# A change to a kernel

A Trainium2 kernel in Tile for eight cores. Each change is traced through the code before it is run; then its result is given, and at the end why.

## The inputs

From the reference program:

~~~python
D_MODEL = 2048
BATCH = 1
SEQ = 256
DEPTH = 2
N_META = 16
D_MIX = 2 * D_MODEL
EPS = 1e-6
POOL_WIDTH = D_MIX // 4
POOL_WINDOWS = (2, 4, 8, 16)
POOL_GROUP = POOL_WIDTH // 4
SSD_WIDTH = D_MIX // 2
SSD_HEADDIM = 64
SSD_HEADS = SSD_WIDTH // SSD_HEADDIM
SSD_GROUPS = 4
SSD_STATE = 128
SSD_CONV = 4
SSD_CHUNK = 128
SSD_CONV_DIM = SSD_WIDTH + 2 * SSD_GROUPS * SSD_STATE
ATTN_WIDTH = D_MIX // 4
ATTN_HEADDIM = 128
ATTN_HEADS = ATTN_WIDTH // ATTN_HEADDIM
ATTN_KV_HEADS = 2
IDX_HEADS = 16
IDX_HEADDIM = 64
INDEX_TOPK = 256
Q_BLOCK = 128
ROPE_THETA = 500000.0
ROPE_FRACTION = 4
SPLIT_SIZES = (POOL_WIDTH, POOL_WIDTH,
               SSD_WIDTH, SSD_CONV_DIM, SSD_HEADS,
               ATTN_HEADS * ATTN_HEADDIM,
               ATTN_KV_HEADS * ATTN_HEADDIM,
               ATTN_KV_HEADS * ATTN_HEADDIM,
               ATTN_WIDTH,
               IDX_HEADS * IDX_HEADDIM, IDX_HEADDIM, IDX_HEADS)
D_IN = sum(SPLIT_SIZES)
def setup_float32(seed: int = 0) -> dict:
    key = jax.random.key(0)
    ks = jax.random.split(key, 14)
    f = jnp.float32
    x = jax.random.normal(ks[0], (BATCH, SEQ, D_MODEL), f)
    meta_tokens = jax.random.normal(ks[1], (N_META, D_MODEL), f)
    pre_norm_w = 1.0 + 0.1 * jax.random.normal(ks[2], (DEPTH, D_MODEL), f)
    post_norm_w = 1.0 + 0.1 * jax.random.normal(ks[3], (DEPTH, D_MODEL), f)
    w_in = jax.random.normal(ks[4], (DEPTH, D_MODEL, D_IN), f) * D_MODEL ** -0.5
    pool_w = jax.random.normal(ks[5], (DEPTH, len(POOL_WINDOWS), POOL_GROUP, POOL_GROUP), f) * POOL_GROUP ** -0.5
    pool_scale = 1.0 + 0.1 * jax.random.normal(ks[6], (DEPTH, POOL_WIDTH), f)
    conv_w = jax.random.normal(ks[7], (DEPTH, SSD_CONV, SSD_CONV_DIM), f) * SSD_CONV ** -0.5
    conv_b = 0.01 * jax.random.normal(ks[8], (DEPTH, SSD_CONV_DIM), f)
    dt0 = jnp.exp(jax.random.uniform(ks[9], (DEPTH, SSD_HEADS), f)
                  * (math.log(0.1) - math.log(0.001)) + math.log(0.001))
    dt_bias = dt0 + jnp.log(-jnp.expm1(-dt0))
    a_log = jnp.log(jax.random.uniform(ks[10], (DEPTH, SSD_HEADS), f, minval=1.0, maxval=16.0))
    d_skip = 1.0 + 0.1 * jax.random.normal(ks[11], (DEPTH, SSD_HEADS), f)
    ssd_norm_w = 1.0 + 0.1 * jax.random.normal(ks[12], (DEPTH, SSD_WIDTH), f)
    w_out = jax.random.normal(ks[13], (DEPTH, D_MIX, D_MODEL), f) * D_MIX ** -0.5
    return {'x': x, 'meta_tokens': meta_tokens, 'pre_norm_w': pre_norm_w, 'post_norm_w': post_norm_w,
            'w_in': w_in, 'pool_w': pool_w, 'pool_scale': pool_scale, 'conv_w': conv_w, 'conv_b': conv_b,
            'dt_bias': dt_bias, 'a_log': a_log, 'd_skip': d_skip, 'ssd_norm_w': ssd_norm_w, 'w_out': w_out}
def setup_float32(seed=0):
    import zlib
    import numpy as np
    out = dict(_drawn_inputs(seed))
    spreads = {}
    factors = {'conv_b': 4.119}
    for name, (base, spread) in spreads.items():
        noise = np.random.default_rng([zlib.crc32(name.encode()), seed]).standard_normal(out[name].shape)
        drawn = base * np.exp(spread * noise) if base else spread * noise
        out[name] = __import__('jax').numpy.asarray(drawn.astype(out[name].dtype))
    for name, factor in factors.items():
        out[name] = (out[name] * factor).astype(out[name].dtype)
    return out
def setup_inputs():
    return {k: jnp.asarray(v).astype(jnp.bfloat16) for k, v in setup_float32(0).items()}
~~~

## The kernel

This version passes the check below. Parts that the changes do not touch are left out, as marked.

~~~python
import math
import numpy as np
import ml_dtypes
from concourse import mybir, bass
BF = mybir.dt.bfloat16
F32 = mybir.dt.float32
AF = mybir.ActivationFunctionType
OP = mybir.AluOpType
AX = mybir.AxisListType
G8 = [list(range(8))]
T = 272
TT = [(0, 128), (128, 128), (256, 16)]
D = 2048
NK = 16
# ... lines 15 to 27 left out
def _consts():
    t = np.arange(T)
    ident = np.eye(128, dtype=np.float32)
    ones = np.ones((128, 128), np.float32)
    pq = np.zeros((128, 128), np.float32)
# ... lines 33 to 35 left out
    pi = np.zeros((128, 128), np.float32)
# ... lines 37 to 40 left out
    dk = np.zeros((128, 128), np.float32)
    pk = np.zeros((128, 128), np.float32)
    for i in range(64):
        dk[i, i] = dk[i, 64 + i] = 1.0
    pk[:64, :64] = pi[:64, :64]
    pk[:64, 64:] = pi[:64, :64]
    delta = np.zeros((128, 34), np.float32)
# ... lines 48 to 50 left out
    U = _pad_rows((t[:, None] <= t[None, :]).astype(np.float32)).reshape(128, -1)
    TRI = _pad_rows((t[:, None] > t[None, :]).astype(np.float32)).reshape(128, -1)
# ... lines 53 to 57 left out
    cb = np.concatenate([ones, pq, pi, dk, pk, delta, U, TRI, gm], axis=1)
# ... lines 59 to 64 left out
    def rope(rot, d, reps):
        half = rot // 2
        inv = np.power(np.float32(500000.0), -(np.arange(half, dtype=np.float32) * 2.0 / rot)).astype(np.float32)
        ang = t.astype(np.float32)[None, :] * inv[:, None]
        c = np.ones((d, T), np.float32)
        s = np.zeros((d, T), np.float32)
        c[:half] = np.cos(ang)
        c[half:rot] = np.cos(ang)
        s[:half] = np.sin(ang)
        s[half:rot] = np.sin(ang)
        return np.tile(c, (reps, 1)), np.tile(s, (reps, 1))
    cq, sq = rope(32, 128, 1)
# ... lines 77 to 96 left out
def kernel(tc, ins, outs):
# ... lines 98 to 108 left out
    vp = nc.vector.partition_id()
    gp = nc.gpsimd.partition_id()
    import contextlib
    es = contextlib.ExitStack()
    with es:
# ... lines 114 to 120 left out
        def ps_mm(shape, dt=F32, name="pmm"):
            return psA.tile(shape, dt, name=name, tag="mm")
        def ps_ix(shape, dt=F32, name="pix"):
            return psI.tile(shape, dt, name=name, tag="ix")
        def ps_cv(shape, dt=F32, name="pcv"):
            return psC.tile(shape, dt, name=name, tag="cv")
        def ps_at(shape, dt=F32, name="pat"):
            return psT.tile(shape, dt, name=name, tag="at")
        act_last = [None]
        def aord(i):
            if act_last[0] is not None:
                tc.add_manual_dep(i.ins, act_last[0].ins.name,
                                  mybir.DependencyInfo(mybir.DependencyClass.NoSync, mybir.DependencyReason.DATA), reason="actset")
            act_last[0] = i
            return i
        def lnexp_set():
            aord(nc.scalar.preload_act_table_set("natural_log_exp_and_others"))
# ... lines 138 to 158 left out
        cb = cpool.tile([128, cb_np.shape[1]], BF, name="cb")
        def C(n, w=None):
            o, k = off[n]
            return cb[:, o:o + (w or k)]
        ident, ones, identf = idt[:], C("ones"), idtf[:]
# ... lines 164 to 168 left out
        W = [{}, {}]
# ... lines 170 to 181 left out
        def load_small(l):
            t = wpool.tile([128, NK, 128], BF, name=f"w{l}_small", tag="w_small")
            W[l]["small"] = t
            nc.vector.memset(t[:, :, 64:128], 0.0)
            for (dst, src, n) in ((0, 8224 + (qd // 2) * 256 + kvh * 128 + (qd % 2) * 64, 64),
                                  (64, 7168 + sp * 4, 4), (96, 10784 + sp * 8, 8), (104, 10848 + sp * 2, 2)):
                wdma(t[:, :, dst:dst + n], WIN[l][:, :, bass.ds(src, n)], depth=8 if l == 0 else 2)
        P = [{}, {}]
        def load_params(l):
# ... lines 191 to 196 left out
            for i, nm in enumerate(("a_log", "dt_bias", "d_skip")):
                q.dma_start(out=ab[:, 4 * i:4 * i + 4], in_=ins[nm][l:l + 1, bass.ds(gp * 4, 4)].broadcast_to([128, 4]))
# ... lines 199 to 202 left out
            for i, src in enumerate((gp * 256, gp * 256 + 128, bcsrc)):
                q.dma_start(out=pr[32 + 4 * i:36 + 4 * i, :], in_=ins["conv_w"][l][:, bass.ds(src, 128)])
            q.dma_start(out=pr[44:46, :], in_=ins["conv_b"][l, bass.ds(gp * 256, 256)].rearrange("(m p) -> m p", p=128))
            q.dma_start(out=pr[46:47, :], in_=ins["conv_b"][l:l + 1, bass.ds(bcsrc, 128)])
            q.dma_start(out=pr[47:48, :], in_=ins["pool_scale"][l:l + 1, bass.ds(gp * 128, 128)])
            q.dma_start(out=pr[48:50, :], in_=ins["ssd_norm_w"][l, bass.ds(gp * 256, 256)].rearrange("(m p) -> m p", p=128))
        def prep_params(l):
            d = P[l]
            pt = ps_cv([128, 50], BF, name="ppar")
            nc.tensor.transpose(pt[:], d["rows"][:], ident[:50, :50])
            c = cpool.tile([128, 52], F32, name=f"p{l}_cols")
            nc.vector.tensor_copy(c[:, 0:50], pt[:])
            for i in range(2):
                for hh in range(2):
                    nc.vector.tensor_copy(c[hh * 64:hh * 64 + 64, 50 + i:51 + i], d["ab"][hh * 64:hh * 64 + 64, 8 + 2 * i + hh:9 + 2 * i + hh])
            d["prew"], d["postw"] = c[:, 0:16], c[:, 16:32]
            d["cw"] = [[c[:, 32 + 4 * i + k:33 + 4 * i + k] for k in range(4)] + [c[:, 44 + i:45 + i]] for i in range(3)]
            d["sc"] = [c[:, 47 + i:48 + i] for i in range(5)]
            dg = cpool.tile([128, 3, 4, 128], BF, name=f"diag{l}", tag="diag")
            for i in (2, 0, 1):
                for k in range(4):
                    nc.gpsimd.tensor_scalar(out=dg[:, i, k, :], in0=ident, scalar1=d["cw"][i][k], scalar2=None, op0=OP.mult)
            d["diag"] = dg
        def load_rest(l):
            t = wpool.tile([128, 2, 128], BF, name=f"w{l}_pw")
            nc.sync.dma_start(out=t[:], in_=ins["pool_w"][l].rearrange("g c d -> (g c) d")[bass.ds(grp * 256, 256), bass.ds(par * 128, 128)].rearrange("(k p) d -> p k d", p=128))
            W[l]["pw"] = t
            t = wpool.tile([128, 4, D], BF, name=f"w{l}_out", tag=f"w_out{l}")
            W[l]["out"] = t
            wdma(t[:, 0, :], w_out[l][bass.ds(sp * 128, 128), :], depth=3 if l == 0 else 2)
            wdma(t[:, 1, :], w_out[l][bass.ds(sp * 256 + 1024, 128), :], depth=3 if l == 0 else 2)
            wdma(t[:, 2, :], w_out[l][bass.ds(sp * 256 + 1152, 128), :], depth=3 if l == 0 else 2)
            wdma(t[:, 3, :], w_out[l][bass.ds(sp * 128 + 3072, 128), :], depth=3 if l == 0 else 2)
# ... lines 236 to 238 left out
        for l in range(2):
            load_small(l)
            load_params(l)
            load_w(l, "iq", [(0, sp * 128 + 9760, 128)], 128)
            if l == 0:
                wdma(cf[:], cf_d[:, :])
                wdma(cb[:], cb_d[:, :])
            load_w(l, "bc", [(0, par * 512 + grp * 128 + 6144, 128)], 128)
            load_w(l, "pv", [(0, sp * 128, 128)], 128)
            if l == 0:
                wdma(pcb[:], pcb_d[bass.ds(sp * 128, 128), :])
                wdma(pcf[:], pcf_d[bass.ds(sp * 128, 128), :])
            load_w(l, "x", [(0, sp * 256 + 4096, 256)], 256)
            load_w(l, "aq", [(0, sp * 128 + 7200, 128)], 128)
            load_w(l, "z", [(0, sp * 256 + 2048, 256)], 256)
            load_w(l, "pg", [(0, sp * 128 + 1024, 128)], 128)
# ... lines 255 to 260 stand in the diff
        nc.vector.tensor_copy(prewf[:], ppw[:])
        uT = xpool.tile([128, NK, T], BF, name="uT", tag="u")
        ss0 = xpool.tile([128, 3], F32, name="ss0")
        rs0 = xpool.tile([128, 3], F32, name="rs0")
        junk = xpool.tile([128, D], BF, name="junk")
        for m in range(NK):
            pt = ps_mm([128, T], BF, name="ptx")
            for i, (t0, n) in enumerate(TT):
                nc.tensor.transpose(pt[:, t0:t0 + n], xt[i][:n, m * 128:(m + 1) * 128], ident[:n, :n])
            nc.vector.tensor_scalar(out=uT[:, m, :], in0=pt[:], scalar1=prewf[:, m:m + 1], scalar2=None, op0=OP.mult)
        for i, (t0, n) in enumerate(TT):
            aord(nc.scalar.activation(junk[:n, :], xt[i][:n, :], AF.Square, accum_out=ss0[:n, i:i + 1]))
        for i, (t0, n) in enumerate(TT):
            aord(nc.scalar.activation(rs0[:n, i:i + 1], ss0[:n, i:i + 1], AF.Ln, bias=epst[:n], scale=1.0 / D))
            aord(nc.scalar.activation(rs0[:n, i:i + 1], rs0[:n, i:i + 1], AF.Exp, scale=-0.5))
        rsr = xpool.tile([128, 8, 34], F32, name="rsr0", tag="rsr")
        prr = ps_cv([128, T], name="prr")
        for i, (t0, n) in enumerate(TT):
            dr = xpool.tile([128, 128], F32, name=f"dr{i}")
            nc.vector.tensor_scalar(out=dr[:n, :n], in0=identf[:n, :n], scalar1=rs0[:n, i:i + 1], scalar2=None, op0=OP.mult)
            nc.tensor.matmul(prr[:, t0:t0 + n], lhsT=onesf[:n, :], rhs=dr[:n, :n], start=True, stop=True)
        nc.vector.tensor_copy(rsr[:].rearrange("p r f -> p (r f)"), prr[:])
        hT = cpool.tile([128, NK, 34], F32, name="hT")
        def own_residual():
            for hf in range(2):
                ph = ps_cv([128, 8, 34], name="ph")
                for m8 in range(8):
                    m = hf * 8 + m8
                    for i, (t0, n) in enumerate(TT):
# ... lines 290 to 296 stand in the diff
                urhs = lambda k: u_all[k // 8][:, :, (k % 8) * 34:(k % 8 + 1) * 34]
# ... lines 298 to 353 stand in the diff
            dtr = wt([128, 3, 4], F32, "dtr")
            nc.vector.tensor_tensor(out=dtr[:], in0=pdt[:], in1=p["ab"][:, 4:8].unsqueeze(1).broadcast_to([128, 3, 4]), op=OP.add)
            dab = wt([128, 3, 4], F32, "dab")
            aord(nc.scalar.activation(dab[:], dtr[:], AF.Abs))
            aord(nc.scalar.activation(dab[:], dab[:], AF.Exp, scale=-1.0))
            aord(nc.scalar.activation(dab[:], dab[:], AF.Ln, bias=1.0))
            dt = wt([128, 3, 4], F32, "dt")
            nc.vector.scalar_tensor_tensor(out=dt[:], in0=dtr[:], scalar=0.0, in1=dab[:], op0=OP.max, op1=OP.add)
            Aex = wt([128, 4], F32, "Aex")
# ... lines 363 to 372 stand in the diff
                    nc.vector.tensor_scalar(out=lh[:n, i, 0:w], in0=TRI[:n, i, 0:w], scalar1=da[:n, i, h:h + 1], scalar2=None, op0=OP.mult)
                pd = ps_cv([128, 432], name="pd")
# ... lines 375 to 379 left out
                nc.tensor.matmul(pd[:16, 416:432], lhsT=lh[:16, 2, 256:272], rhs=U[:16, 2, 256:272], start=True, stop=True)
                E = wt([128, 432], BF, f"E{h}")
# ... lines 382 to 397 stand in the diff
                    m = nr * 34
                    pr = ps_ix([128, T], name="pr")
                    nc.tensor.matmul(pr[:m, :], lhsT=qi_r[h2 * 64:(h2 + 1) * 64, r0:r0 + nr, :].rearrange("p r f -> p (r f)"), rhs=ki2[h2 * 64:(h2 + 1) * 64, :], start=True, stop=True)
                    rw = wt([128, T], BF, f"rw{h2}{c}")
                    if (h2 + c) % 2:
# ... lines 403 to 411 stand in the diff
            work = [wt([34, T], F32, f"work{i}") for i in range(2)]
            nc.vector.tensor_tensor(out=work[0][:], in0=psc[:], in1=pcf[:34, :T], op=OP.add)
# ... lines 414 to 418 left out
            selb = wt([34, T], F32, "selb")
            nc.vector.tensor_scalar(out=selb[:], in0=work[0][:], scalar1=-2.0e38, scalar2=NEG, op0=OP.is_gt, op1=OP.mult)
# ... lines 421 to 479 stand in the diff
            gps = ps_cv([128, 432], name="gps")
            nc.tensor.matmul(gps[:, 0:272], lhsT=Bt[:, 0:128], rhs=Ct, start=True, stop=True)
# ... lines 482 to 484 left out
            nc.vector.tensor_tensor(out=gmk[:, 0:416], in0=gps[:, 0:416], in1=C("gm")[:, 0:416], op=OP.mult)
            nc.vector.tensor_tensor(out=gmk[:16, 416:432], in0=gps[:16, 416:432], in1=C("gm")[:16, 416:432], op=OP.mult)
            Ms = []
            for h in range(4):
                M = wt([128, 432], BF, f"M{h}")
# ... lines 490 to 536 stand in the diff
                pyd = ps_cv([128, T], name="pyd")
                for hh in range(2):
# ... lines 539 to 541 left out
                    c0 = h * 64
                    nc.tensor.matmul(o, lhsT=xdt[:, 0, c0:c0 + 64], rhs=M[:, 0:272], start=True, stop=False)
                    nc.tensor.matmul(o[:, 128:272], lhsT=xdt[:, 1, c0:c0 + 64], rhs=M[:, 272:416], start=False, stop=False)
                    nc.tensor.matmul(o[:, 256:272], lhsT=xdt[:16, 2, c0:c0 + 64], rhs=M[:16, 416:432], start=False, stop=True)
# ... lines 546 to 551 stand in the diff
            ssr = wt([1, T], F32, "ssr")
            nc.vector.tensor_copy(ssr[:], pss[:])
            ss_all = wt([8, T], F32, "ss_all")
            with tc.collective(replica_groups=G8, shared_outs=[ss_all[:]], sems=1, stream="b") as cc:
# ... lines 556 to 561 stand in the diff
            aord(nc.scalar.activation(rsg[:], prs[:], AF.Ln, bias=epst[:], scale=1.0 / 512))
            aord(nc.scalar.activation(rsg[:], rsg[:], AF.Exp, scale=-0.5))
            for i in range(2):
# ... lines 565 to 573 stand in the diff
                    nc.tensor.matmul(pl[:qn, k0:k0 + kn], lhsT=maskT[:kn, kt, q0:q0 + qn], rhs=ident[:kn, :kn], start=False, stop=kt == qt)
                st = wt([128, 4], F32, f"st{qt}")
                nc.vector.tensor_reduce(out=st[:qn, 0:1], in_=pl[:qn, :kend], axis=AX.X, op=OP.max)
                nc.vector.tensor_scalar(out=st[:qn, 1:2], in0=st[:qn, 0:1], scalar1=-scale, scalar2=None, op0=OP.mult)
                Pt = wt([128, T], BF, f"Pt{qt}")
# ... lines 579 to 589 stand in the diff
            nc.vector.tensor_tensor(out=mix[:, 3, :], in0=po[:], in1=ags[:], op=OP.mult)
            osb_t = wt([128, 4, 8, 136], BF, "osb_t")
# ... lines 592 to 597 stand in the diff
                    po_ = ps_mm([128, T], name="pout")
                    for k in range(4):
                        nc.tensor.matmul(po_[:], lhsT=Wl["out"][:, k, m * 128:(m + 1) * 128], rhs=mix[:, k, :], start=k == 0, stop=k == 3)
                    dst = osb_t[:, pc, :, m4 * 34:(m4 + 1) * 34]
                    src = po_[:].rearrange("p (s f) -> p s f", s=8)
                    if m % 2:
                        nc.scalar.copy(dst, src)
                    else:
                        nc.vector.tensor_copy(dst, src)
                with tc.collective(replica_groups=G8, shared_outs=[orv[pc][:]], sems=1, stream="ab"[pc % 2]) as cc:
# ... lines 608 to 620 stand in the diff
                    nc.tensor.matmul(pq_[:], lhsT=ones, rhs=sqt[:, m // 4, (m % 4) * 34:(m % 4 + 1) * 34], start=m == 0, stop=m == 15)
                aord(nc.scalar.activation(r, pq_[:], AF.Ln, bias=epst[:], scale=1.0 / D))
                aord(nc.scalar.activation(r, r, AF.Exp, scale=-0.5))
            r1 = wt([128, 34], F32, "r1")
            token_rs(sq, r1[:])
            def post_add(dst, m0, nm):
                nc.vector.tensor_tensor(out=t1[:, m0:m0 + nm, :], in0=t1[:, m0:m0 + nm, :], in1=r1[:].unsqueeze(1).broadcast_to([128, nm, 34]), op=OP.mult)
                nc.vector.tensor_tensor(out=dst, in0=hT[:, m0:m0 + nm, :], in1=t1[:, m0:m0 + nm, :], op=OP.add)
            if l == 0:
                prep_params(1)
                ub = wt([128, 2, 8, 34], BF, "ub")
                sq2 = wt([128, 4, 136], BF, "sq2")
                u_all = [xpool.tile([128, 8, 272], BF, name=f"u_all{i}", tag=("junk", "u")[i]) for i in range(2)]
# ... lines 634 to 639 stand in the diff
                        inc = cc.remote_dma_broadcast_einops(u_all[h][:], ub[:, h].rearrange("p m f -> p (m f)"), remote_sem=rc, repeat="R p f -> S p R f")
# ... lines 641 to 646 stand in the diff
                    inc = cc.remote_dma_broadcast_einops(rsr[:], r2[:], remote_sem=rc, repeat="R p f -> S p R f")
                    cc.wait_inc(rc, inc, acquire=[rsr[:]])
            else:
# ... lines 650 to 653 left out
                for a in range(4):
                    post_add(hb[:, a * 4:a * 4 + 4, :], a * 4, 4)
                    pf = ps_ix([34, 512], BF, name="pf")
                    for b in range(4):
                        nc.tensor.transpose(pf[:, b * 128:(b + 1) * 128], hb[:, a * 4 + b, :], ident)
                    ot = wt([34, 512], BF, f"ot{a}")
                    nc.scalar.copy(ot[:], pf[:])
                    with tc.collective(replica_groups=G8, shared_outs=[oq[a]], sems=1, stream="ab"[a % 2]) as cc:
                        (rc,) = cc.sems
                        inc = cc.remote_dma_broadcast_einops(oq[a], ot[:], remote_sem=rc, repeat="R p f -> S p R f")
                        cc.wait_inc(rc, inc, acquire=[oq[a]])
# ... lines 665 to 667 left out
~~~

## The check

Each version is built for the chip and then run in the instruction-level simulator with its race detector on. The run must end, and the outputs must be finite and agree with the reference within bounds. A version can fail by a data race, a semaphore race, a deadlock, NaN or inf, wrong values, a read of memory that it has not written, or a refusal by the build. The simulator fills memory that was never written with NaN and refuses most reads of bytes that still belong to an earlier tile. Tile gives a tile its slot at its first write; tiles of one tag take their slots in the order in which the code first writes them, while other ready work may be reordered; a deadlock over slots is found when the kernel is built. The race detector takes semaphore waits and drains, with what follows from them, as order. Queue order serves between TensorE's matmuls and transposes, except in the row-tile case below; on another engine it does not order a compute instruction's write after an earlier compute instruction's read, whatever the distance. It also counts as data races, when nothing orders them, two engines on one PSUM bank and 32-partition quadrant, reads included; two matmuls from different row tiles of one tiling mode into one bank and quadrant; and two Pool instructions in which different Q7 cores both read or both write the same 16 partitions, the cores being counted from each operand's start partition. A wait on an engine's compute instruction covers its earlier compute instructions. Most reads of SBUF or PSUM bytes last written under another tensor's name are refused, padding included.

## Change 1, to the kernel above

~~~diff
--- before.py
+++ after.py
@@ -255,6 +255,7 @@
             load_w(l, "ag", [(0, sp * 128 + 8736, 128)], 128)
             load_rest(l)
         Cq, Sq, Ci, Si = (cf[:, i * T:(i + 1) * T] for i in range(4))
+        es.enter_context(tc.manual_schedule(engines={mybir.EngineType.PE}))
         prewf = cpool.tile([128, NK], F32, name="prewf")
         ppw = ps_cv([128, 16], BF, name="ppw")
         nc.tensor.transpose(ppw[:], pw0[:], ident[:16, :16])
@@ -290,7 +291,32 @@
                         nc.tensor.matmul(ph[:, m8, :], lhsT=xt[i][:n, m * 128:(m + 1) * 128],
                                          rhs=pcb[:n, 3 * T + i * 34:3 * T + (i + 1) * 34], start=i == 0, stop=i == 2)
                 nc.vector.tensor_copy(hT[:, hf * 8:(hf + 1) * 8, :], ph[:])
+        class Bg:
+            def __init__(self, items):
+                self.items, self.done, self.g = list(items), set(), self.gen()
+            def gen(self):
+                for nm, w, c0, evac in self.items:
+                    ps = ps_mm([128, T], name="pproj")
+                    for k in range(NK):
+                        nc.tensor.matmul(ps[:], lhsT=W[cur[0]][w][:, k, c0:c0 + 128], rhs=urhs(k), start=k == 0, stop=k == NK - 1)
+                        if k == NK - 1:
+                            evac(ps)
+                            self.done.add(nm)
+                        yield
+            def run(self, n):
+                for _ in range(n):
+                    if next(self.g, 0) == 0:
+                        return
+            def until(self, nm):
+                while nm not in self.done:
+                    next(self.g)
+        cur = [0]
+        def warm(n):
+            pw = ps_at([128, T], name="pwarm")
+            for _ in range(n):
+                nc.tensor.matmul(pw[:], lhsT=ident, rhs=cb[:, 0:T], start=True, stop=True)
         for l in range(2):
+            cur[0] = l
             if l == 0:
                 urhs = lambda k: uT[:, k, :]
             else:
@@ -298,56 +324,72 @@
             rrow = rsr[:].rearrange("p r f -> p (r f)")
             p = P[l]
             Wl = W[l]
-            n_ = lambda s: f"{s}"
             TAGS = {"bcy_all": "big1", "osb_t": "big1", "orv0": "kv_all", "orv1": "yg", "orv2": "bcg", "ot0": "E0", "ot1": "E1", "ot2": "E2", "ot3": "E3", "hb": "ub", "sq": "sqt", "sq2": "sqt", "ysq": "sqt", "selb": "rp1"}
             def wt(shape, dt, name):
                 if name[:2] == "lh":
                     return wk.tile(shape, dt, name=name, tag="lh", bufs=2)
                 return wk.tile(shape, dt, name=name, tag=TAGS.get(name, name))
-            def proj(name, c0=0):
-                ps = ps_mm([128, T], name="pproj")
-                for k in range(NK):
-                    nc.tensor.matmul(ps[:], lhsT=Wl[name][:, k, c0:c0 + 128], rhs=urhs(k), start=k == 0, stop=k == NK - 1)
-                return ps
-            ps = proj("small")
-            smb = wt([128, T], BF, "smb")
-            smf = wt([128, 384], F32, "smf")
-            nc.vector.memset(smf[64:96, T:384], 0.0)
-            nc.vector.tensor_tensor(out=smb[:], in0=ps[:], in1=rrow, op=OP.mult)
-            nc.vector.tensor_tensor(out=smf[64:96, 0:T], in0=ps[64:96, :], in1=rrow[64:96, :], op=OP.mult)
-            crs = wt([128, T], F32, "crs")
-            srs = wt([128, T], F32, "srs")
-            nc.gpsimd.tensor_tensor(out=crs[:], in0=Cq, in1=rrow, op=OP.mult)
-            nc.gpsimd.tensor_tensor(out=srs[:], in0=Sq, in1=rrow, op=OP.mult)
-            if l == 0:
-                prep_params(0)
-            def rope(outap, x_ps_or_sb, xb, perm, cc, s_, pst):
+            def rope(outap, x_, xb, perm, cc, s_, pst):
                 psw = pst([128, T], name="psw")
                 nc.tensor.matmul(psw[:], lhsT=perm, rhs=xb, start=True, stop=True)
                 t1 = wt([128, T], F32, "rp1")
                 t2 = wt([128, T], F32, "rp2")
-                nc.vector.tensor_tensor(out=t1[:], in0=x_ps_or_sb, in1=cc, op=OP.mult)
+                nc.vector.tensor_tensor(out=t1[:], in0=x_, in1=cc, op=OP.mult)
                 nc.vector.tensor_tensor(out=t2[:], in0=psw[:], in1=s_, op=OP.mult)
                 nc.vector.tensor_tensor(out=outap, in0=t1[:], in1=t2[:], op=OP.add)
-            ps = proj("iq")
+            smb = wt([128, T], BF, "smb")
+            smf = wt([128, 384], F32, "smf")
+            crs = wt([128, T], F32, "crs")
+            srs = wt([128, T], F32, "srs")
             iqb = wt([128, T], BF, "iqb")
-            nc.scalar.copy(iqb[:], ps[:])
             qi = wt([128, 8, 34], BF, "qi")
-            rope(qi[:].rearrange("p s f -> p (s f)"), ps[:], iqb[:], C("pi"), Ci, Si, ps_ix)
             kv_all = wt([64, 8, T], BF, "kv_all")
             ik_all = wt([64, T], BF, "ik_all")
             qi_r = wt([128, 8, 34], BF, "qi_r")
             iw_r = wt([2, 8, 34], BF, "iw_r")
-            with tc.collective(replica_groups=G8, shared_outs=[ik_all[:], qi_r[:], iw_r[:]], sems=1, stream="a") as cc:
-                (rc,) = cc.sems
-                inc = cc.remote_dma_broadcast_einops(ik_all[:], smb[96:104, :], remote_sem=rc, repeat="R p f -> S (R p) f")
-                inc += cc.remote_dma_broadcast_einops(iw_r[:], smb[104:106, :].rearrange("p (s f) -> p s f", s=8), remote_sem=rc, rearrange="R p S f -> S p R f")
-                inc += cc.remote_dma_broadcast_einops(qi_r[:], qi[:], remote_sem=rc, rearrange="R p S f -> S p R f")
-                cc.wait_inc(rc, inc, acquire=[ik_all[:], qi_r[:], iw_r[:]])
-            with tc.collective(replica_groups=G8, shared_outs=[kv_all[:]], sems=1, stream="b") as cc:
-                (rc,) = cc.sems
-                inc = cc.remote_dma_broadcast_einops(kv_all[:], smb[0:64, :], remote_sem=rc, repeat="R p f -> S p R f")
-                cc.wait_inc(rc, inc, acquire=[kv_all[:]])
+            xps = [wt([128, T + 3], BF, f"xpad{i}") for i in range(3)]
+            pvb = wt([128, T], BF, "pvb")
+            aqb = wt([128, T], BF, "aqb")
+            zs = wt([128, 2, T], BF, "zs")
+            pgs = wt([128, T], BF, "pgs")
+            ags = wt([128, T], BF, "ags")
+            hold = {}
+            def ev_small(ps):
+                nc.vector.memset(smf[64:96, T:384], 0.0)
+                nc.vector.tensor_tensor(out=smb[:], in0=ps[:], in1=rrow, op=OP.mult)
+                with tc.collective(replica_groups=G8, shared_outs=[ik_all[:], iw_r[:]], sems=1, stream="a") as cc:
+                    (rc,) = cc.sems
+                    inc = cc.remote_dma_broadcast_einops(ik_all[:], smb[96:104, :], remote_sem=rc, repeat="R p f -> S (R p) f")
+                    inc += cc.remote_dma_broadcast_einops(iw_r[:], smb[104:106, :].rearrange("p (s f) -> p s f", s=8), remote_sem=rc, rearrange="R p S f -> S p R f")
+                    cc.wait_inc(rc, inc, acquire=[ik_all[:], iw_r[:]])
+                nc.vector.tensor_tensor(out=smf[64:96, 0:T], in0=ps[64:96, :], in1=rrow[64:96, :], op=OP.mult)
+            def ev_iq(ps):
+                nc.scalar.copy(iqb[:], ps[:])
+                hold["iq"] = ps
+            def ev_x(i):
+                def f(ps):
+                    nc.vector.memset(xps[i][:, 0:3], 0.0)
+                    nc.vector.tensor_tensor(out=xps[i][:, 3:], in0=ps[:], in1=rrow, op=OP.mult)
+                return f
+            def ev_pv(ps):
+                nc.vector.tensor_tensor(out=pvb[:], in0=ps[:], in1=rrow, op=OP.mult)
+            def ev_aq(ps):
+                nc.scalar.copy(aqb[:], ps[:])
+                hold["aq"] = ps
+            def ev_silu(outap, nm):
+                def f(ps):
+                    zr = wt([128, T], BF, nm)
+                    nc.vector.tensor_tensor(out=zr[:], in0=ps[:], in1=rrow, op=OP.mult)
+                    aord(nc.scalar.activation(outap, zr[:], AF.Silu))
+                return f
+            bg = Bg([("small", "small", 0, ev_small), ("iq", "iq", 0, ev_iq), ("bc", "bc", 0, ev_x(2)), ("pv", "pv", 0, ev_pv),
+                     ("x0", "x", 0, ev_x(0)), ("x1", "x", 128, ev_x(1)), ("aq", "aq", 0, ev_aq),
+                     ("z0", "z", 0, ev_silu(zs[:, 0, :], "zr0")), ("z1", "z", 128, ev_silu(zs[:, 1, :], "zr1")),
+                     ("pg", "pg", 0, ev_silu(pgs[:], "pgr")), ("ag", "ag", 0, ev_silu(ags[:], "agr"))])
+            bg.until("small")
+            nc.gpsimd.tensor_tensor(out=crs[:], in0=Cq, in1=rrow, op=OP.mult)
+            nc.gpsimd.tensor_tensor(out=srs[:], in0=Sq, in1=rrow, op=OP.mult)
+            bg.run(6)
             pdt = ps_cv([128, 3, 4], name="pdt")
             for i in range(3):
                 nc.tensor.matmul(pdt[:, i, :], lhsT=smf[64:68, i * 128:(i + 1) * 128], rhs=identf[64:68, 64:68], start=True, stop=True)
@@ -363,10 +405,39 @@
             aord(nc.scalar.activation(Aex[:], p["ab"][:, 0:4], AF.Exp))
             da = wt([128, 3, 4], F32, "da")
             nc.vector.scalar_tensor_tensor(out=da[:], in0=dt[:], scalar=-1.0, in1=Aex[:].unsqueeze(1).broadcast_to([128, 3, 4]), op0=OP.mult, op1=OP.mult)
+            bg.until("iq")
+            bg.run(4)
+            rope(qi[:].rearrange("p s f -> p (s f)"), hold["iq"][:], iqb[:], C("pi"), Ci, Si, ps_ix)
+            with tc.collective(replica_groups=G8, shared_outs=[qi_r[:]], sems=1, stream="b") as cc:
+                (rc,) = cc.sems
+                inc = cc.remote_dma_broadcast_einops(qi_r[:], qi[:], remote_sem=rc, rearrange="R p S f -> S p R f")
+                cc.wait_inc(rc, inc, acquire=[qi_r[:]])
+            with tc.collective(replica_groups=G8, shared_outs=[kv_all[:]], sems=1, stream="a") as cc:
+                (rc,) = cc.sems
+                inc = cc.remote_dma_broadcast_einops(kv_all[:], smb[0:64, :], remote_sem=rc, repeat="R p f -> S p R f")
+                cc.wait_inc(rc, inc, acquire=[kv_all[:]])
+            bg.run(4)
+            ki2 = wt([128, T], BF, "ki2")
+            pk1 = ps_ix([128, T], name="pk1")
+            nc.tensor.matmul(pk1[:], lhsT=C("dk")[:64], rhs=ik_all[:], start=True, stop=True)
+            rope(ki2[:], pk1[:], ik_all[:], C("pk")[:64], Ci, Si, ps_ix)
+            chunks = [(0, 3), (3, 3), (6, 2)]
+            pw_ = ps_ix([128, 3, 2], name="pw_")
+            wcol = wt([128, 3, 2], F32, "wcol")
+            for c, (r0, nr) in enumerate(chunks):
+                nc.tensor.matmul(pw_[:nr * 34, c, :], lhsT=iw_r[:, r0:r0 + nr, :].rearrange("p r f -> p (r f)"), rhs=ident[0:2, 0:2], start=True, stop=True)
+            nc.vector.tensor_copy(wcol[:102, 0:2, :], pw_[:102, 0:2, :])
+            nc.vector.tensor_copy(wcol[:68, 2, :], pw_[:68, 2, :])
+            dws = {}
+            for h2 in range(2):
+                for c, (r0, nr) in enumerate(chunks):
+                    dw = wt([128, 34], BF, f"dw{h2}{c}")
+                    nc.vector.tensor_scalar(out=dw[:nr * 34, :], in0=C("delta")[:nr * 34, :], scalar1=wcol[:nr * 34, c, h2:h2 + 1], scalar2=None, op0=OP.mult)
+                    dws[h2, c] = dw
             U = C("U").rearrange("p (k t) -> p k t", k=3)
             TRI = C("TRI").rearrange("p (k t) -> p k t", k=3)
             Es = []
-            for h in range(4):
+            def decay(h):
                 lh = wt([128, 3, T], BF, f"lh{h}")
                 for i, w in enumerate((128, 256, 272)):
                     n = TT[i][1]
@@ -382,16 +453,12 @@
                 aord(nc.scalar.activation(E[:, 0:416], pd[:, 0:416], AF.Exp))
                 aord(nc.scalar.activation(E[:16, 416:432], pd[:16, 416:432], AF.Exp))
                 Es.append(E)
-            ki2 = wt([128, T], BF, "ki2")
-            pk1 = ps_ix([128, T], name="pk1")
-            nc.tensor.matmul(pk1[:], lhsT=C("dk")[:64], rhs=ik_all[:], start=True, stop=True)
-            rope(ki2[:], pk1[:], ik_all[:], C("pk")[:64], Ci, Si, ps_ix)
-            chunks = [(0, 3), (3, 3), (6, 2)]
-            pw_ = ps_ix([128, 3, 2], name="pw_")
-            wcol = wt([128, 3, 2], F32, "wcol")
-            for c, (r0, nr) in enumerate(chunks):
-                nc.tensor.matmul(pw_[:nr * 34, c, :], lhsT=iw_r[:, r0:r0 + nr, :].rearrange("p r f -> p (r f)"), rhs=ident[0:2, 0:2], start=True, stop=True)
-                nc.vector.tensor_copy(wcol[:nr * 34, c, :], pw_[:nr * 34, c, :])
+            if l == 0:
+                prep_params(0)
+            decay(0)
+            bg.run(3)
+            decay(1)
+            bg.run(3)
             rws = []
             for h2 in range(2):
                 for c, (r0, nr) in enumerate(chunks):
@@ -403,9 +470,8 @@
                         nc.scalar.activation(rw[:m, :], pr[:m, :], AF.Relu)
                     else:
                         nc.vector.tensor_scalar(out=rw[:m, :], in0=pr[:m, :], scalar1=0.0, scalar2=None, op0=OP.max)
-                    dw = wt([128, 34], BF, f"dw{h2}{c}")
-                    nc.vector.tensor_scalar(out=dw[:m, :], in0=C("delta")[:m, :], scalar1=wcol[:m, c, h2:h2 + 1], scalar2=None, op0=OP.mult)
-                    rws.append((rw, m, dw))
+                    rws.append((rw, m, dws[h2, c]))
+                    bg.run(2)
             psc = ps_ix([34, T], name="psc")
             for i, (rw, m, dw) in enumerate(rws):
                 nc.tensor.matmul(psc[:], lhsT=dw[:m, :], rhs=rw[:m, :], start=i == 0, stop=i == 5)
@@ -421,59 +487,75 @@
             selm = wt([34, 384], BF, "selm")
             nc.vector.memset(selm[:, T:], 0.0)
             nc.vector.tensor_tensor(out=selm[:, :T], in0=selb[:], in1=pcf[:34, :T], op=OP.min)
-            pms = ps_ix([128, 3, 34], BF, name="pms")
-            for i in range(3):
-                nc.tensor.transpose(pms[:, i, :], selm[:, i * 128:(i + 1) * 128], ident[:34, :34])
-            mts = wt([128, 102], BF, "mts")
-            nc.vector.tensor_copy(mts[:], pms[:].rearrange("p a b -> p (a b)"))
-            mt_all = wt([128, 8, 102], BF, "mt_all")
-            with tc.collective(replica_groups=G8, shared_outs=[mt_all[:]], sems=1, stream="a") as cc:
-                (rc,) = cc.sems
-                inc = cc.remote_dma_broadcast_einops(mt_all[:], mts[:], remote_sem=rc, repeat="R p f -> S p R f")
-                cc.wait_inc(rc, inc, acquire=[mt_all[:]])
-            maskT = wt([128, 3, 8, 34], BF, "maskT")
-            nc.vector.tensor_copy(maskT[:], mt_all[:].rearrange("p r (k j) -> p k r j", k=3))
-            maskT = maskT[:].rearrange("p k r j -> p k (r j)")
-            if l == 0:
-                own_residual()
-            diag = p["diag"]
-            def conv_silu(ps, i, outap):
-                xp = wt([128, T + 3], BF, f"xpad{i}")
-                nc.vector.memset(xp[:, 0:3], 0.0)
-                nc.vector.tensor_tensor(out=xp[:, 3:], in0=ps[:], in1=rrow, op=OP.mult)
+            def conv_silu(i, outap):
                 pc = ps_cv([128, T], name="pconv")
                 for k in range(4):
-                    nc.tensor.matmul(pc[:], lhsT=diag[:, i, k, :], rhs=xp[:, k:k + T], start=k == 0, stop=k == 3)
+                    nc.tensor.matmul(pc[:], lhsT=p["diag"][:, i, k, :], rhs=xps[i][:, k:k + T], start=k == 0, stop=k == 3)
                 aord(nc.scalar.activation(outap, pc[:], AF.Silu, bias=p["cw"][i][4]))
+            bg.run(2)
+            decay(2)
+            bg.run(2)
+            decay(3)
+            bg.until("bc")
+            bg.run(5)
             bcy = wt([128, 2, T], BF, "bcy")
-            conv_silu(proj("bc"), 2, bcy[:, 0, :])
-            ps = proj("pv")
-            pvb = wt([128, T], BF, "pvb")
-            nc.vector.tensor_tensor(out=pvb[:], in0=ps[:], in1=rrow, op=OP.mult)
+            conv_silu(2, bcy[:, 0, :])
+            bg.until("pv")
+            bg.run(5)
             pvt_ps = ps_cv([128, 3, 128], BF, name="pvt_ps")
             pvt = wt([128, 3, 128], BF, "pvt")
             for i, (t0, n) in enumerate(TT):
                 nc.tensor.transpose(pvt_ps[:n, i, :], pvb[:, t0:t0 + n], ident)
-                nc.vector.tensor_copy(pvt[:n, i, :], pvt_ps[:n, i, :])
+            nc.scalar.copy(pvt[:, 0:2, :], pvt_ps[:, 0:2, :])
+            nc.scalar.copy(pvt[:16, 2, :], pvt_ps[:16, 2, :])
+            bg.run(5)
             py = ps_cv([128, T], name="py")
             for i, (t0, n) in enumerate(TT):
                 nc.tensor.matmul(py[:, t0:], lhsT=pvt[:n, i, :], rhs=pcb[:n, i * T + t0:(i + 1) * T], start=i == 0, stop=i == 2)
-            nc.vector.tensor_copy(bcy[:, 1, :], py[:])
+            nc.scalar.copy(bcy[:, 1, :], py[:])
             bcy_all = wt([128, 8, 2 * T], BF, "bcy_all")
             with tc.collective(replica_groups=G8, shared_outs=[bcy_all[:]], sems=1, stream="b") as cc:
                 (rc,) = cc.sems
                 inc = cc.remote_dma_broadcast_einops(bcy_all[:], bcy[:].rearrange("p a t -> p (a t)"), remote_sem=rc, repeat="R p f -> S p R f")
                 cc.wait_inc(rc, inc, acquire=[bcy_all[:]])
             xs = wt([128, 2, T], BF, "xs")
-            for i in range(2):
-                conv_silu(proj("x", i * 128), i, xs[:, i, :])
+            bg.until("x0")
+            bg.run(5)
+            conv_silu(0, xs[:, 0, :])
+            bg.until("x1")
+            bg.run(5)
+            conv_silu(1, xs[:, 1, :])
+            if l == 0:
+                prep_params(1)
+            bg.run(6)
             xdt = wt([128, 3, 256], BF, "xdt")
+            px = ps_cv([128, 3, 256], BF, name="px")
             for i, (t0, n) in enumerate(TT):
-                px = ps_cv([128, 256], BF, name="px")
                 for j in range(2):
-                    nc.tensor.transpose(px[:n, j * 128:(j + 1) * 128], xs[:, j, t0:t0 + n], ident)
-                nc.vector.tensor_tensor(out=xdt[:n, i, :].rearrange("p (h c) -> p h c", h=4), in0=px[:n, :].rearrange("p (h c) -> p h c", h=4),
-                                        in1=dt[:n, i, :].unsqueeze(2).broadcast_to([n, 4, 64]), op=OP.mult)
+                    nc.tensor.transpose(px[:n, i, j * 128:(j + 1) * 128], xs[:, j, t0:t0 + n], ident)
+            for n, a, b in ((128, 0, 2), (16, 2, 3)):
+                nc.vector.tensor_tensor(out=xdt[:n, a:b, :].rearrange("p i (h c) -> p (i h) c", h=4), in0=px[:n, a:b, :].rearrange("p i (h c) -> p (i h) c", h=4),
+                                        in1=dt[:n, a:b, :].rearrange("p i h -> p (i h)").unsqueeze(2).broadcast_to([n, 4 * (b - a), 64]), op=OP.mult)
+            kraw = wt([128, T], BF, "kraw")
+            vraw = wt([64, 2, T], BF, "vraw")
+            kv4 = (vp // 4) * 4
+            nc.vector.tensor_copy(kraw[0:64, :], kv_all[:, bass.ds(kv4, 1), :].rearrange("p a t -> p (a t)"))
+            nc.vector.tensor_copy(kraw[64:128, :], kv_all[:, bass.ds(kv4 + 1, 1), :].rearrange("p a t -> p (a t)"))
+            nc.vector.tensor_copy(vraw[:], kv_all[:, bass.ds(kv4 + 2, 2), :])
+            kT = wt([128, T], BF, "kT")
+            rope(kT[:], kraw[:], kraw[:], C("pq"), Cq, Sq, ps_at)
+            bg.until("aq")
+            bg.run(4)
+            qT = wt([128, T], BF, "qT")
+            rope(qT[:], hold["aq"][:], aqb[:], C("pq"), crs[:], srs[:], ps_at)
+            bg.run(4)
+            vt = wt([128, 3, 128], BF, "vt")
+            pv = ps_at([128, 3, 128], BF, name="pv")
+            for i, (t0, n) in enumerate(TT):
+                for j in range(2):
+                    nc.tensor.transpose(pv[:n, i, j * 64:(j + 1) * 64], vraw[:, j, t0:t0 + n], ident[:64, :64])
+            nc.scalar.copy(vt[:, 0:2, :], pv[:, 0:2, :])
+            nc.scalar.copy(vt[:16, 2, :], pv[:16, 2, :])
             bcg = wt([128, 2, 2 * T], BF, "bcg")
             nc.vector.tensor_copy(bcg[:], bcy_all[:, bass.ds((vp // 2) * 2, 2), :])
             Bt, Ct = bcg[:, 0, 0:T], bcg[:, 1, 0:T]
@@ -490,47 +572,7 @@
                 nc.vector.tensor_tensor(out=M[:, 0:416], in0=Es[h][:, 0:416], in1=gmk[:, 0:416], op=OP.mult)
                 nc.vector.tensor_tensor(out=M[:16, 416:432], in0=Es[h][:16, 416:432], in1=gmk[:16, 416:432], op=OP.mult)
                 Ms.append(M)
-            ps = proj("aq")
-            aqb = wt([128, T], BF, "aqb")
-            nc.scalar.copy(aqb[:], ps[:])
-            qT = wt([128, T], BF, "qT")
-            rope(qT[:], ps[:], aqb[:], C("pq"), crs[:], srs[:], ps_at)
-            kraw = wt([128, T], BF, "kraw")
-            vraw = wt([64, 2, T], BF, "vraw")
-            kv4 = (vp // 4) * 4
-            nc.vector.tensor_copy(kraw[0:64, :], kv_all[:, bass.ds(kv4, 1), :].rearrange("p a t -> p (a t)"))
-            nc.vector.tensor_copy(kraw[64:128, :], kv_all[:, bass.ds(kv4 + 1, 1), :].rearrange("p a t -> p (a t)"))
-            nc.vector.tensor_copy(vraw[:], kv_all[:, bass.ds(kv4 + 2, 2), :])
-            kT = wt([128, T], BF, "kT")
-            rope(kT[:], kraw[:], kraw[:], C("pq"), Cq, Sq, ps_at)
-            vt = wt([128, 3, 128], BF, "vt")
-            for i, (t0, n) in enumerate(TT):
-                pv = ps_at([128, 128], BF, name="pv")
-                for j in range(2):
-                    nc.tensor.transpose(pv[:n, j * 64:(j + 1) * 64], vraw[:, j, t0:t0 + n], ident[:64, :64])
-                nc.vector.tensor_copy(vt[:n, i, :], pv[:n, :])
-            zs = wt([128, 2, T], BF, "zs")
-            for i in range(2):
-                ps = proj("z", i * 128)
-                zr = wt([128, T], BF, f"zr{i}")
-                nc.vector.tensor_tensor(out=zr[:], in0=ps[:], in1=rrow, op=OP.mult)
-                aord(nc.scalar.activation(zs[:, i, :], zr[:], AF.Silu))
-            ps = proj("pg")
-            pgs = wt([128, T], BF, "pgs")
-            pgr = wt([128, T], BF, "pgr")
-            nc.vector.tensor_tensor(out=pgr[:], in0=ps[:], in1=rrow, op=OP.mult)
-            aord(nc.scalar.activation(pgs[:], pgr[:], AF.Silu))
-            pz = ps_cv([128, T], name="pz")
-            for i in range(2):
-                nc.tensor.matmul(pz[:], lhsT=Wl["pw"][:, i, :], rhs=bcg[:, i, T:2 * T], start=i == 0, stop=i == 1)
-            mix = wt([128, 4, T], BF, "mix")
-            nc.vector.scalar_tensor_tensor(out=mix[:, 0, :], in0=pz[:], scalar=p["sc"][0], in1=pgs[:], op0=OP.mult, op1=OP.mult)
-            ps = proj("ag")
-            ags = wt([128, T], BF, "ags")
-            agr = wt([128, T], BF, "agr")
-            nc.vector.tensor_tensor(out=agr[:], in0=ps[:], in1=rrow, op=OP.mult)
-            aord(nc.scalar.activation(ags[:], agr[:], AF.Silu))
-            lnexp_set()
+            bg.until("z1")
             yg = wt([128, 2, T], F32, "yg")
             ysq = wt([128, 2, T], BF, "ysq")
             for i in range(2):
@@ -546,6 +588,8 @@
                 nc.vector.scalar_tensor_tensor(out=yg[:, i, :], in0=xs[:, i, :], scalar=p["sc"][3 + i], in1=pyd[:], op0=OP.mult, op1=OP.add)
                 nc.vector.tensor_tensor(out=yg[:, i, :], in0=yg[:, i, :], in1=zs[:, i, :], op=OP.mult)
                 nc.scalar.activation(ysq[:, i, :], yg[:, i, :], AF.Square)
+                bg.run(4)
+            bg.run(4)
             pss = ps_cv([1, T], name="pss")
             for i in range(2):
                 nc.tensor.matmul(pss[:], lhsT=ones[:, 0:1], rhs=ysq[:, i, :], start=i == 0, stop=i == 1)
@@ -556,6 +600,27 @@
                 (rc,) = cc.sems
                 inc = cc.remote_dma_broadcast_einops(ss_all[:], ssr[:], remote_sem=rc, repeat="R p f -> S (R p) f")
                 cc.wait_inc(rc, inc, acquire=[ss_all[:]])
+            pms = ps_ix([128, 3, 34], BF, name="pms")
+            for i in range(3):
+                nc.tensor.transpose(pms[:, i, :], selm[:, i * 128:(i + 1) * 128], ident[:34, :34])
+            mts = wt([128, 102], BF, "mts")
+            nc.vector.tensor_copy(mts[:], pms[:].rearrange("p a b -> p (a b)"))
+            mt_all = wt([128, 8, 102], BF, "mt_all")
+            with tc.collective(replica_groups=G8, shared_outs=[mt_all[:]], sems=1, stream="a") as cc:
+                (rc,) = cc.sems
+                inc = cc.remote_dma_broadcast_einops(mt_all[:], mts[:], remote_sem=rc, repeat="R p f -> S p R f")
+                cc.wait_inc(rc, inc, acquire=[mt_all[:]])
+            maskT = wt([128, 3, 8, 34], BF, "maskT")
+            nc.vector.tensor_copy(maskT[:], mt_all[:].rearrange("p r (k j) -> p k r j", k=3))
+            maskT = maskT[:].rearrange("p k r j -> p k (r j)")
+            bg.until("pg")
+            pz = ps_cv([128, T], name="pz")
+            for i in range(2):
+                nc.tensor.matmul(pz[:], lhsT=Wl["pw"][:, i, :], rhs=bcg[:, i, T:2 * T], start=i == 0, stop=i == 1)
+            mix = wt([128, 4, T], BF, "mix")
+            nc.vector.scalar_tensor_tensor(out=mix[:, 0, :], in0=pz[:], scalar=p["sc"][0], in1=pgs[:], op0=OP.mult, op1=OP.mult)
+            bg.until("ag")
+            lnexp_set()
             prs = ps_cv([128, T], name="prs")
             nc.tensor.matmul(prs[:], lhsT=pcf[:8, T:T + 128], rhs=ss_all[:], start=True, stop=True)
             rsg = wt([128, T], F32, "rsg")
@@ -565,9 +630,10 @@
                 nc.vector.scalar_tensor_tensor(out=mix[:, 1 + i, :], in0=yg[:, i, :], scalar=p["sc"][1 + i], in1=rsg[:], op0=OP.mult, op1=OP.mult)
             PT = wt([128, 3, T], BF, "PT")
             scale = 128.0 ** -0.5
+            Pts = []
             for qt, (q0, qn) in enumerate(TT):
-                kend = TT[qt][0] + TT[qt][1]
-                pl = ps_ix([128, T], name="pl")
+                kend = q0 + qn
+                pl = (ps_ix, ps_ix, ps_at)[qt]([128, T], name="pl")
                 nc.tensor.matmul(pl[:qn, :kend], lhsT=qT[:, q0:q0 + qn], rhs=kT[:, :kend], start=True, stop=False)
                 for kt in range(qt + 1):
                     k0, kn = TT[kt]
@@ -579,11 +645,20 @@
                 nc.scalar.activation(Pt[:qn, :kend], pl[:qn, :kend], AF.Exp, bias=st[:qn, 1:2], scale=scale, accum_out=st[:qn, 2:3])
                 nc.vector.reciprocal(st[:qn, 3:4], st[:qn, 2:3])
                 nc.vector.tensor_scalar(out=Pt[:qn, :kend], in0=Pt[:qn, :kend], scalar1=st[:qn, 3:4], scalar2=None, op0=OP.mult)
+                Pts.append(Pt)
+            if l == 0:
+                own_residual()
+            else:
+                warm(16)
+            ptp = ps_cv([128, 3, T], BF, name="ptp")
+            for qt, (q0, qn) in enumerate(TT):
                 for kt in range(qt + 1):
                     k0, kn = TT[kt]
-                    ptp = ps_at([128, 128], BF, name="ptp")
-                    nc.tensor.transpose(ptp[:kn, :qn], Pt[:qn, k0:k0 + kn], ident[:qn, :qn])
-                    nc.vector.tensor_copy(PT[:kn, kt, q0:q0 + qn], ptp[:kn, :qn])
+                    nc.tensor.transpose(ptp[:kn, kt, q0:q0 + qn], Pts[qt][:qn, k0:k0 + kn], ident[:qn, :qn])
+            nc.vector.tensor_copy(PT[:, 0, :], ptp[:, 0, :])
+            nc.scalar.copy(PT[:, 1, 128:], ptp[:, 1, 128:])
+            nc.scalar.copy(PT[:16, 2, 256:], ptp[:16, 2, 256:])
+            warm(3)
             po = ps_at([128, T], name="po")
             for kt, (k0, kn) in enumerate(TT):
                 nc.tensor.matmul(po[:, k0:], lhsT=vt[:kn, kt, :], rhs=PT[:kn, kt, k0:], start=kt == 0, stop=kt == 2)
@@ -592,6 +667,13 @@
             orv = [wt([128, 8, 136], BF, f"orv{i}") for i in range(4)]
             sq = wt([128, 4, 136], BF, "sq")
             t1 = wt([128, 16, 34], F32, "nt1")
+            def reduce(pc):
+                pr_ = ps_cv([128, 136], name="pred")
+                for r in range(8):
+                    nc.tensor.matmul(pr_[:], lhsT=ident, rhs=orv[pc][:, r, :], start=r == 0, stop=r == 7)
+                nc.scalar.activation(sq[:, pc, :], pr_[:], AF.Square)
+                nc.vector.tensor_tensor(out=t1[:, pc * 4:pc * 4 + 4, :], in0=pr_[:].rearrange("p (m f) -> p m f", m=4),
+                                        in1=p["postw"][:, pc * 4:pc * 4 + 4].unsqueeze(2).broadcast_to([128, 4, 34]), op=OP.mult)
             for pc in range(4):
                 for m4 in range(4):
                     m = pc * 4 + m4
@@ -608,13 +690,14 @@
                     (rc,) = cc.sems
                     inc = cc.remote_dma_broadcast_einops(orv[pc][:], osb_t[:, pc], remote_sem=rc, rearrange="R p S f -> S p R f")
                     cc.wait_inc(rc, inc, acquire=[orv[pc][:]])
-            for pc in range(4):
-                pr_ = ps_cv([128, 136], name="pred")
-                for r in range(8):
-                    nc.tensor.matmul(pr_[:], lhsT=ident, rhs=orv[pc][:, r, :], start=r == 0, stop=r == 7)
-                nc.scalar.activation(sq[:, pc, :], pr_[:], AF.Square)
-                nc.vector.tensor_tensor(out=t1[:, pc * 4:pc * 4 + 4, :], in0=pr_[:].rearrange("p (m f) -> p m f", m=4),
-                                        in1=p["postw"][:, pc * 4:pc * 4 + 4].unsqueeze(2).broadcast_to([128, 4, 34]), op=OP.mult)
+                if pc == 2:
+                    reduce(0)
+            reduce(1)
+            warm(4)
+            reduce(2)
+            warm(4)
+            reduce(3)
+            warm(2)
             def token_rs(sqt, r):
                 pq_ = ps_at([128, 34], name="ptok")
                 for m in range(16):
@@ -634,6 +717,8 @@
                 for h in range(2):
                     post_add(hT[:, h * 8:h * 8 + 8, :], h * 8, 8)
                     nc.vector.tensor_tensor(out=ub[:, h], in0=hT[:, h * 8:h * 8 + 8, :], in1=P[1]["prew"][:, h * 8:h * 8 + 8].unsqueeze(2).broadcast_to([128, 8, 34]), op=OP.mult)
+                    if h == 1:
+                        warm(8)
                     aord(nc.scalar.activation(sq2[:, 2 * h:2 * h + 2, :], hT[:, h * 8:h * 8 + 8, :].rearrange("p (a m) f -> p a (m f)", a=2), AF.Square))
                     with tc.collective(replica_groups=G8, shared_outs=[u_all[h][:]], sems=1, stream="ab"[h]) as cc:
                         (rc,) = cc.sems
@@ -641,6 +726,7 @@
                         cc.wait_inc(rc, inc, acquire=[u_all[h][:]])
                 r2 = wt([128, 34], F32, "r2")
                 token_rs(sq2, r2[:])
+                warm(24)
                 rsr = xpool.tile([128, 8, 34], F32, name="rsr1", tag="rsr")
                 with tc.collective(replica_groups=G8, shared_outs=[rsr[:]], sems=1, stream="a") as cc:
                     (rc,) = cc.sems
~~~

### Trace

1. The diff, hunk by hunk.
 - Line 255: `tc.manual_schedule(engines={...PE})` fixes TensorE issue to code order.
 - 290: class `Bg`, `cur`, `warm` (tag "at", reads `ident`, `cb[:, 0:T]`).
 - 298: `proj` goes; evacuation functions come; tiles are named early; collectives are `ik_all, iw_r` on "a".
 - 363/382: `qi_r` on "b", `kv_all` on "a"; `ki2`, `wcol`, `dws` earlier; `decay(h)`; `prep_params(0)` later.
 - 403–421: `bg.run(2)` in the index loop; the `pms`/`mt_all` block leaves.
 - Line 421–490: conv, pool, `px` in one bank, an added earlier call of `prep_params(1)`, K/V/Q preparation earlier, `pv` in one bank.
 - 490–556: z/pg/ag through `bg`; mask exchange after `ss_all`; `pz`, `lnexp_set` later.
 - 565–589: `pl` in ix, ix, at; `own_residual` later; one `ptp` tile.
 - 592–641: `reduce(pc)`, `warm` calls.

2. Does `Bg` count correctly? One `next` is one matmul; at k = 15 `evac` and `done.add` precede the `yield`, so `until("small")` stops after 16. In numbers: run(6) gives iq 6; until iq 16; run(4) bc 4; run(4) bc 8; 3+3 gives bc 14; six run(2) finish bc and reach pv 10; 2+2 gives pv 14; run(5) finishes pv and gives x0 3; then 8 and 13. After until x0, run(5) gives x1 5; after until x1, 5+6 gives aq 11; after until aq, 4+4 gives z0 8; until z1 finishes both. Three run(4) give pg 12; until pg and until ag end it. `next(self.g, 0) == 0` is false for a yielded None, so the early return is only for exhaustion. Every projection of a layer ends inside that layer, so the late-bound `urhs`, `rrow` and `cur[0]` are the right ones.

3. Can the fixed PE order close a cycle over tag "mm"? `hold["iq"]` keeps iq's bank while bc's first four matmuls are issued ahead of the rope matmul. The reader that frees it is `nc.vector.tensor_tensor(out=t1[:], in0=x_, in1=cc, ...)`, which needs iq's PSUM and `cf` and no later PE instruction. `iqb` is a ScalarE copy of the same bank. Even one slot would drain: bc would wait on a VectorE read that waits on nothing from bc. The same holds for aq and z0: the `t1` multiply needs `crs`, written by GpSimd right after small. The bufs lines are left out, but no value of them makes this wait circular.

4. Other PSUM tags. ix: `pk1`, then `psw`, with `t1` reading `pk1` independently of `psw`; `pw_` then needs only VectorE reads. `pr` tiles are read by Relu or max. `pl` for qt 0 and 1 is read by max and Exp, neither needing PE. at: `pl` qt 2 is likewise freed before `warm(16)` or `po`. `pwarm` has no reader, and is free once its matmuls finish. cv: `pd`, `pconv`, `pvt_ps`, `py`, `px`, `gps`, `pyd`, `ptp`, `pred` are each read by VectorE or ScalarE with inputs from earlier PE work. No reader needs a matmul behind the waiting one.

5. ScalarE order by `aord`. The chain follows code order: Abs/Exp/Ln, Aex, E0..E3, conv Silu for 2, 0, 1, z0, z1, pg, ag, then `lnexp_set`, rsg. Could a link point backwards against PE? E3 precedes conv 2 in both orders; x0 and x1 Silus precede z0. Consistent, so no cycle.

6. `prep_params(1)` inside layer 0: `dg` carries tag "diag". Could diag1 overwrite taps still to be read? The readers of diag0 are `conv_silu` 2, 0, 1, all above the call, the last of them, `conv_silu(1, xs[:, 1, :])`, directly before it. Its transpose reads `d["rows"]`, filled by queue `q` with offsets from `gp`, the GpSimd register, so those loads sit beside the weight queue and not behind it. `prep_params(0)` stands before the first use of `p["diag"]` and `p["cw"]`; `dtr` and `Aex` need only `p["ab"]`, from `load_params`.

7. Coverage of the merged copies.
 - `wcol[:102, 0:2]`: c = 0, 1 each write 3·34 = 102 rows; c = 2 writes 68. Complete.
 - `pvt_ps`, `pv`, `px`: i = 0, 1 fill 128 rows, i = 2 fills 16; the copies take `[:, 0:2]` and `[:16, 2]`.
 - `ptp`: kt 0 gets q 0–127, 128–255, 256–271; kt 1 gets 128–271; kt 2 gets 256–271 on 16 rows. `PT[:, 0, :]`, `PT[:, 1, 128:]`, `PT[:16, 2, 256:]` match, and `po` reads `PT[:kn, kt, k0:]`, exactly those.
 - Bytes: `px` 3·256·2 = 1536, `ptp` 3·272·2 = 1632, both inside 2048.

8. Shapes of `xdt`: strides for i and h are 256 and 64 with h = 4, so `(i h)` merges; 8 or 4 groups of 64 match the broadcast `dt`. One PSUM input and one SBUF input, as the Trainium skill's PSUM page allows (at most one tensor input from PSUM on VectorE).

9. Merged banks. The skill's PSUM page says a 2-byte transpose clears the bank's written bits and writes slots in pairs. Nothing accumulates in `px`, `pv`, `pvt_ps` or `ptp`; counts 128, 64 and 16 are even and starts fall on 4-byte words, so each element lands in place. Row tiles in `ptp`: K is 128, 128, 16, all starting at row 0, so no two are different row tiles of one mode. `px` is all K = 128, `pv` all K = 64 at row 0. `pwarm` is K = 128 throughout.

10. Two engines on one bank: `ptp` is read by VectorE (`PT[:, 0, :]`) and ScalarE. Is that a collision? They are reads of one tile, and Tile serializes any same-bank pair of two engines within a tensor. `smb` and `smf` are both VectorE reads.

11. Shared SBUF tags. rp1 in write order: iq, ki2, selb, kT, qT; `selm` consumes selb before kT's write, and depends on no later rope. sqt: ysq (read by pss), sq (read by ptok), sq2. bcg then orv2: `pz` reads `bcg` before the output projection. yg then orv1: mix reads `yg` first. kv_all then orv0: `kraw`, `vraw` are earlier. big1: `bcg` copy precedes `osb_t`. Tiles named early take a slot only when written. No tag is new and no SBUF tile is larger than before, so no SBUF space grows.

12. Written before read: `xps` gets columns 0–2 by memset and 3–274 at evacuation, before `conv_silu`, whose last slice ends at 3+272. `smf` gets rows 64–95 in full before `pdt`. `hT` is written by `own_residual` before `post_add`. `cb[:, 0:272]` comes from the `cf`/`cb` loads. `xt`'s tags are left out; `u_all` takes only "junk" and "u", after uT's last projection.

13. Collectives: six per layer before the output, in one program order on all cores. Every wait is on data whose producer stands earlier on PE: `qi` before `pk1`, `bcy` before `gps`, `pss` and `pms` before `prs` and `pl`, piece 0 before `reduce(0)` at pc 2. No core waits on something a peer issues only after waiting on it. Each block keeps its own `wait_inc` with its own `inc`.

14. Weighing. The riskiest new accesses are the held projection banks under the fixed PE order; `in0=x_` in rope frees them without later PE work. The merged banks are fully written where read. No fault is met; the forecast is that the check passes, with remaining doubt in the unprinted pool sizes and queue helpers.

Verdict before the run: it passes the check (chance of passing: 86 in 100).

### Result

The version passed the check.

## Why change 1 passed

A near version read memory that it had not written, or went out of bounds:

~~~text
concourse.bass_interp.WorkerFailure: Worker process crashed during simulation: 1 (exit code 1), 2 (exit code 1), 3 (exit code 1), 4 (exit code 1), 5 (exit code 1), 7 (exit code 1), 8 (exit code 1)
Worker 1 raised RuntimeError: Attempt to read data for psum tensor pw__479 (id: 26) accessed memory that's potentially conflicting with
- pk1_470 (line 124, id: 24)
(The other workers' errors are in this exception's `raised`, and on stderr.)
~~~

From that version to this one:

~~~diff
--- before.py
+++ after.py
@@ -427,5 +427,6 @@
             for c, (r0, nr) in enumerate(chunks):
                 nc.tensor.matmul(pw_[:nr * 34, c, :], lhsT=iw_r[:, r0:r0 + nr, :].rearrange("p r f -> p (r f)"), rhs=ident[0:2, 0:2], start=True, stop=True)
-            nc.vector.tensor_copy(wcol[:102], pw_[:102])
+            nc.vector.tensor_copy(wcol[:102, 0:2, :], pw_[:102, 0:2, :])
+            nc.vector.tensor_copy(wcol[:68, 2, :], pw_[:68, 2, :])
             dws = {}
             for h2 in range(2):
~~~

The near version broke in the merged evacuation of `pw_`. `chunks` is (0, 3), (3, 3), (6, 2), so the three matmuls into `pw_[:nr * 34, c, :]` write 102, 102 and 68 rows. In column pair c = 2, rows 68 to 101 are never written under the name `pw_`.

The near version's `wcol[:102], pw_[:102]` read those rows too. Its message says that a read of psum tensor `pw__479` met memory potentially conflicting with `pk1_470`. Both come from `ps_ix`, tag "ix". The message does not name the rows, but rows 68 to 101 of c = 2 are the only unwritten part of that read, and the two copies that replace it, in the version that passed, leave out exactly those rows and nothing else. The check's stated rule decides: most reads of bytes last written under another tensor's name are refused, this VectorE copy's among them.

Here `wcol[:102, 0:2, :]` and `wcol[:68, 2, :]` cover exactly the written rows. The earlier kernel was protected by copying `pw_[:nr * 34, c, :]` inside the loop. The later reader takes `wcol[:nr * 34, c, h2:h2 + 1]`, so even the near version's stale rows would never enter a product. By the code alone that version's values would survive; on a chip it is not run.

The trace in hindsight. The forecast was right. Step 7 decided it: "c = 0, 1 each write 3·34 = 102 rows; c = 2 writes 68", matched against both copies. No step's conclusion proves false here, but one example in step 13 is mispaired: `pk1` reads `ik_all`, which is sent from `smb` after the small projection, while `qi` is sent into `qi_r`, first read by the matmul into `pr`. Both producers still stand earlier on TensorE, so the step's claim holds. Step 14 ranked the held projection banks as riskiest, while the near run failed on the `wcol` evacuation that step 7 had closed. Steps 3 and 4 argued without pool depths, which are left out; step 6's account of `d["rows"]` and queue `q`, and step 12's remark on the tags of `xt`, lean on left-out lines. The pass settles these doubts for the simulator's build and run: no slot cycle under the fixed TensorE order, and no refused overwrite of `xt`.

To carry over. When per-chunk copies out of a shared PSUM tile are merged into one, compute the rows each chunk's matmul writes and check that the merged read stays inside them, above all for a shorter last chunk.
